# A change to a kernel

A Trainium2 kernel in raw Bass. Each change is traced through the code before it is run; then its result is given, and at the end why.

## The inputs

From the reference program:

~~~python
D_MODEL = 1024
BATCH = 1
SEQ = 256
DEPTH = 2
MIX_WIDTH = D_MODEL
RWKV_WIDTH = MIX_WIDTH // 2
HEAD_SIZE = 64
RWKV_HEADS = RWKV_WIDTH // HEAD_SIZE
DECAY_LORA = 64
AAA_LORA = 64
MV_LORA = 32
GATE_LORA = 128
RWKV_COLS = 3 * RWKV_WIDTH + DECAY_LORA + AAA_LORA + GATE_LORA
POOL_WIDTH = MIX_WIDTH - RWKV_WIDTH
POOL_WINDOWS = (2, 4, 8, 16)
POOL_GROUP = POOL_WIDTH // len(POOL_WINDOWS)
IN_COLS = RWKV_COLS + POOL_WIDTH
GN_EPS = 64e-5
NORM_EPS = 1e-6
N_KEYS = 128
N_EXPERTS = N_KEYS * N_KEYS
PEER_HEADS = 8
PEER_QDIM = 256
PEER_HALF = PEER_QDIM // 2
PEER_TOPK = 16
TOK_BLOCK = 128
N_A_LAYERS = DEPTH // 2
N_B_LAYERS = DEPTH - N_A_LAYERS
D_RNN = D_MODEL
LRU_HEADS = 4
LRU_BLOCK = D_RNN // LRU_HEADS
CONV_WIDTH = 4
LRU_C = 8.0
MLA_HEADS = 16
QK_NOPE = 64
QK_ROPE = 32
V_HEAD = 64
Q_LORA = 384
KV_LORA = 256
ROPE_THETA = 10000.0
Q_BLOCK = 128
ATTN_SCALE = 1.0 / math.sqrt(QK_NOPE + QK_ROPE)
N_EXPERTS_2 = N_KEYS * N_KEYS
PEER_HALF_2 = PEER_QDIM // 2
def setup_inputs(seed=0):
    out = dict(first_inputs(seed))
    for name, value in second_inputs(seed + 1).items():
        if name != "x":
            out[name + "_2"] = value
    return out
def setup_inputs(seed=0):
    import zlib
    import numpy as np
    out = dict(_drawn_inputs(seed))
    spreads = {}
    factors = {'ln1_g': 4.77,
     'w_up': 5.05,
     'a0': 3.014,
     'a_up': 3.254,
     'vres_down': 5.455,
     'vres_mu': 6.845,
     'vres_v0': 5.183,
     'vres_up': 5.301,
     'k_k': 43.416,
     'k_a': 4.692,
     'r_k': 3.383,
     'lnx_g': 23.485,
     'lnx_b': 21.514,
     'pool_scale': 5.471,
     'ln2_g': 3.833,
     'lnf_g': 3.636,
     'norm_mix_g_2': 2.712,
     'norm_ffn_g_2': 3.09,
     'lru_ba_2': 8.0,
     'lru_bx_2': 5.598,
     'kv_ada_b_2': 5.929,
     'kv_norm_g_2': 8.0,
     'mla_kv_latent_g_2': 7.328,
     'mla_q_latent_g_2': 8.0,
     'final_g_2': 7.761}
    for name, (base, spread) in spreads.items():
        noise = np.random.default_rng([zlib.crc32(name.encode()), seed]).standard_normal(out[name].shape)
        drawn = base * np.exp(spread * noise) if base else spread * noise
        out[name] = __import__('jax').numpy.asarray(drawn.astype(out[name].dtype))
    for name, factor in factors.items():
        out[name] = (out[name] * factor).astype(out[name].dtype)
    return out
~~~

## The kernel

This version passes the check below. Parts that the changes do not touch are left out, as marked.

~~~python
from contextlib import ExitStack, contextmanager
import numpy as np
import concourse.bass as bass
from concourse import mybir
F32 = mybir.dt.float32
F32R = mybir.dt.float32r
U32 = mybir.dt.uint32
I32 = mybir.dt.int32
ALU = mybir.AluOpType
ACT = mybir.ActivationFunctionType
AX = mybir.AxisListType
P = 128
T = 256
D = 1024
DC = D // P
TT = T // P
# ... lines 17 to 20 left out
HEADS = 8
TOPK = 16
KEYS = 128
EXPERTS = KEYS * KEYS
GN_EPS = 64e-5
EPS = 1e-6
# ... lines 27 to 32 left out
RAW = 4
# ... lines 34 to 54 left out
_cols("cq_g", 3)
_cols("freq", 1)
# ... lines 57 to 95 stand in the diff
              "Z0", "X1", "XT1", "Z1", "X2", "XT2", "Gm", "Z2", "X3", "XT3", "Z3", "X4", "XT4", "Z4", "XT5",
              "XA", "U0", "RpT", "Q", "W", "Y"):
    PRODUCTS += [(_name, 0), (_name, 1)]
BY_ACT = ("At", "Bt", "Kt", "Vt", "Gm", "XA", "U0")
NTH = {p: n for n, p in enumerate(PRODUCTS)}
# ... lines 101 to 112 left out
    turns = (count - k) // 4
# ... lines 114 to 121 left out
class Seen:
    def __init__(self, eng, chain):
        self.eng, self.chain_sem, self.base, self.here = eng, chain, {}, None
    def __call__(self, sem, k=1):
# ... lines 126 to 128 left out
        else:
            i, per, got = self.here
            got[sem.name] = got.get(sem.name, 0) + k
            at = self.base.get(sem.name, 0) + got[sem.name]
            self.eng.wait_ge(sem, at if i is None else i * per[sem.name] + at)
# ... lines 134 to 138 left out
    def link(self, ins, sem=None):
        sem = sem or self.chain_sem
        ins.then_inc(sem, 1)
        self(sem)
    @contextmanager
    def loop(self, turns, per):
        per = {s.name: k for s, k in per.items()}
        with self.eng.Fori(0, turns) as i:
            self.here = (i, per, {})
            yield i
            got = self.here[2]
        assert got == per, (got, per)
        self.here = None
        for s, k in per.items():
            self.base[s] = self.base.get(s, 0) + turns * k
def build(nc, x_in_dram, w_tiles, u_tiles, v_tiles, params, consts, lora, lru_w, mla_w, mla_uv, keys_t, pool_inv,
          positions, out):
    with ExitStack() as ctx:
        def sb(name, shape, dt=F32):
            return ctx.enter_context(nc.sbuf_tensor(name, shape, dt))
        def sem(name):
            return ctx.enter_context(nc.semaphore(name))
        arena = sb("arena", [P, KEYS * T])
        raw = sb("raw", [P, RAW, D])
        t_hi = sb("t_hi", [P, SPL, D], F32R)
# ... lines 164 to 168 left out
        cst = sb("cst", [P, 4, P])
        mods = sb("mods", [P, 2, 48])
# ... lines 171 to 177 stand in the diff
        ident, ones, head_ones, iota = (cst[:, k, :] for k in range(4))
        def pcol(name):
            a, n = PCOLS[name]
            return par[:, a:a + n]
        def carve(spec):
            at, got = 0, {}
            for name, shape in spec:
                size = int(np.prod(shape))
                v = arena[:, at:at + size]
                if len(shape) > 1:
                    names = " ".join(f"a{k}" for k in range(len(shape)))
                    v = v.rearrange(f"p ({names}) -> p {names}", **{f"a{k}": s for k, s in enumerate(shape)})
                got[name] = v
# ... lines 191 to 197 stand in the diff
                    ("a", quad), ("gate", quad), ("K", quad), ("R", quad), ("bonus", quad), ("y", quad),
                    ("lora", (20, P)), ("masks", (NCONST, CH)), ("pa", (4, T + 16)), ("pb", (4, T + 16)),
                    ("inv", quad)])
        wide = carve([("w", (DC, T))])["w"]
# ... lines 202 to 217 left out
        def ml_at(name):
            return {"uq": DC * T + 7 * T}[name]
        choice = [("s2", (P,)), ("cand", (HEADS, 256)), ("c2", (256,)), ("eq", (HEADS // 2, TOPK, TOPK)),
# ... lines 221 to 227 stand in the diff
                    ("sc", (TT, 16, P)), *choice])
        sum_sb = carve([("w", (DC, T)), ("keys", (16, P)), ("sum", (TT, D))])["sum"]
        oh1 = sb("oh1", [P, 2, 4, P])
# ... lines 231 to 236 stand in the diff
                     "Gm", "XA", "U0", "RpT", "Q"):
# ... lines 238 to 242 left out
        for k, c in enumerate(pair_at):
            c.update(A=chunks_of(rk["A"], k), B=chunks_of(rk["B"], k), K=chunks_of(rk["K"], k),
                     R=chunks_of(rk["R"], k), V=chunks_of(rk["rw"][:, 8:12, :], k))
        wa_hi, wa_lo = h_hi, h_lo
        def pair_bank(bank):
            return ps[:, bank, :].rearrange("p (j g k) -> p j g k", j=2, g=G4)
        loaded = [sem(f"loaded{k}") for k in range(RAW)]
        hi_done = sem("hi_done")
        lo_done = sem("lo_done")
        tile_used = sem("tile_used")
        taken = sem("taken")
        par_in = sem("par_in")
# ... lines 255 to 261 stand in the diff
        squares = sem("squares")
        sumsq = sem("sumsq")
        ms_ready = sem("ms_ready")
        root = sem("root")
        normed = sem("normed")
        h_up = sem("h_up")
        h_split = sem("h_split")
# ... lines 269 to 312 left out
        chosen = sem("chosen")
# ... lines 314 to 316 left out
        hot = sem("hot")
        gates_t = sem("gates_t")
        gated = sem("gated")
        wah = sem("wah")
# ... lines 321 to 327 left out
        def _(sp):
# ... lines 329 to 344 stand in the diff
                    elif source == "u":
                        src = u_tiles[bass.ds(s0 * KEYS + k, 1)].rearrange("a p n -> p (a n)")
                    else:
                        src = v_tiles[s0, :, bass.ds(k, 1), :].rearrange("p a n -> p (a n)")
                    sp.dma_start(raw[:, slot, :], src).then_inc(loaded[slot], 16)
# ... lines 350 to 353 left out
            sp.wait_ge(fin, 1)
            sp.dma_start(out, wide).then_inc(out_done, 16)
            sp.wait_ge(out_done, 16)
        @block.gpsimd
        def _(pool):
            seen = Seen(pool, chains["pool"])
            def pooling(l):
                pool.wait_ge(small_in, SMALL[f"mix{l}"])
# ... lines 362 to 366 left out
                bufs = [pa, pb]
                for k, win in enumerate(WINDOWS):
                    src, dst, back = bufs[k % 2], bufs[(k + 1) % 2], win // 2
                    seen.link(pool.tensor_tensor(dst[:, k:, 16:], src[:, k:, 16:], src[:, k:, 16 - back:16 + T - back],
                                                 ALU.add))
                    seen.link(pool.tensor_tensor(dst[:, k, 16:], dst[:, k, 16:], rk["inv"][:, k, :], ALU.mult))
                    last = pool.tensor_tensor(dst[:, k, 16:], dst[:, k, 16:], z[:, 14 + k, 1:], ALU.subtract)
# ... lines 374 to 379 stand in the diff
                if l < 2:
                    pool.dma_start(rk["lora"], lora[l]).then_inc(small_in, 16)
                    for h in (0, CH):
# ... lines 383 to 388 stand in the diff
                else:
                    a = ml_at("uq")
                    pool.dma_start(arena[:, a:a + 64 * P].rearrange("p (m k) -> p m k", k=P), mla_w).then_inc(small_in, 16)
                    pool.dma_start(ml["uv"], mla_uv).then_inc(small_in, 16)
                    pool.dma_start(ml["posi"].bitcast(I32), positions[0:1, :].broadcast_to([P, T])).then_inc(small_in, 16)
                    for tt in range(TT):
                        pool.dma_start(ml["posqi"][:, tt:tt + 1].bitcast(I32),
# ... lines 396 to 406 stand in the diff
                act.copy(t_hi[:, j % SPL, :], raw[:, j % RAW, :]).then_inc(hi_done, 1)
            def uppers(name):
                tiles_in_loops(act, *SEGS[name][:2], lambda n, j, k, i: upper(n, j, i, name))
            def project(name, take_out):
                first, count = SEGS[name][:2]
                upper(first, first, None, name)
                upper(first + 1, first + 1, None, name)
                def step(n, j, k, i):
                    upper(n, j, i, name)
                    take_out(k, j % 2).then_inc(taken, 1)
                tiles_in_loops(act, first + 2, count - 2, step)
                for k in (count - 2, count - 1):
                    act.wait_ge(tile_used, first + k + 1)
# ... lines 420 to 435 stand in the diff
            def modulate(shift):
                seen(normed)
                for c in range(DC):
                    ins = act.activation(wide[:, c, :], wide[:, c, :], ACT.Identity, bias=shift[:, c:c + 1],
                                         scale=gain[:, c:c + 1])
                seen.link(ins)
                ins = act.copy(h_hi[:, :, :], wide)
                ins.then_inc(h_up, 1)
            def split_upper(ready, k=1):
                seen(ready, k)
                act.copy(h_hi[:, :, :], wide).then_inc(h_up, 1)
            def rwkv(l):
                rw = rk["rw"]
                project(f"in{l}", lambda k, b: act.copy(rk["z"][:, at(k), 1:], ps[:, b:b + 1, 0:T]))
                seen(shifted)
                act.activation(rw[0:64, 12, :], rw[0:64, 12, :], ACT.Tanh).then_inc(lora_in, 1)
                act.activation(rw[:, 13, :], rw[:, 13, :], ACT.Sigmoid).then_inc(lora_in, 1)
                seen(lora_mm)
                for g in range(G4):
                    lo, hi = ps[:, 2 + g // 2, (g % 2) * T:(g % 2 + 1) * T], ps[:, 4 + g // 2, (g % 2) * T:(g % 2 + 1) * T]
                    d = act.activation(rk["dec"][:, g, :], lo, ACT.Sigmoid, bias=pcol(f"w0{l}")[:, g:g + 1])
                    act.activation(rk["a"][:, g, :], hi, ACT.Sigmoid, bias=pcol(f"a0{l}")[:, g:g + 1])
                for g in range(G4):
                    ins = act.copy(rk["gate"][:, g, :], ps[:, 6 + g // 2, (g % 2) * T:(g % 2 + 1) * T])
                if l:
                    for g in range(G4):
                        ins = act.activation(rk["tmp"][:, g, :], ps[:, g // 2, (g % 2) * T:(g % 2 + 1) * T], ACT.Sigmoid,
                                             bias=pcol("vres_v0")[:, g:g + 1])
                seen.link(ins)
                act.activation(rk["dec"], rk["dec"], ACT.Exp, scale=-DECAY).then_inc(lora_out, 1)
                seen(hsum)
                act.activation(rk["tmp"].rearrange("p (b g) t -> p b (g t)", b=2), ps[:, 2:4, :], ACT.Sqrt)\
                    .then_inc(hroot, 1)
                chunks(l)
                seen(hsum_in, 4)
                act.activation(rk["tmp"], rk["tmp"], ACT.Sqrt).then_inc(hroot, 1)
                seen(hsum, 3)
                split_upper(mix_ready)
            def chunks(l):
                def out_of(name, k):
                    act.wait_ge(pe_blk, l * PAIR_STEPS + NTH[name, k] + 1)
                    act.copy(pair_at[k][name], pair_bank(NTH[name, k] % 8)).then_inc(blk_copied, 1)
# ... lines 478 to 480 left out
            def lru():
# ... lines 482 to 485 left out
                act.activation(lr["sp"][:, 1, :], lr["sp"][:, 1, :], ACT.Ln, bias=ones[:, 0:1]).then_inc(sp_b, 1)
# ... lines 487 to 499 left out
            def attention():
# ... lines 501 to 507 left out
                for _ in range(2):
                    seen(ms_ready)
                    act.activation(ml["rinv"], ml["rinv"], ACT.Sqrt).then_inc(root, 1)
# ... lines 511 to 527 left out
            def peer(l):
                project(f"q{l}", lambda k, b: act.copy(tk["q"][:, at(k), :], ps[:, b:b + 1, 0:T]))
                for tt in range(TT):
                    for b in range(4):
                        seen(score_mm)
                        act.copy(tk["sc"][:, tt, 4 * b:4 * b + 4, :].rearrange("p a k -> p (a k)"),
# ... lines 534 to 544 stand in the diff
                for tt in range(TT):
                    b = STEPS * tt + SOFT + 3
                    in_loops(act, name, a, b, step)
                    a = b
                    seen(sm_in)
                    act.activation(tk["e"][:, 2], tk["e"][:, 2], ACT.Exp).then_inc(sm_exp, 1)
                in_loops(act, name, a, SC_SLOT + 2, step)
                seen(ranked)
                in_loops(act, name, SC_SLOT + 2, TK_SLOT + 2, step)
                act.wait_ge(sel_ready, TT * (l + 1))
# ... lines 555 to 578 stand in the diff
                    attention()
# ... lines 580 to 591 left out
        def _(dve):
            seen = Seen(dve, chains["dve"])
# ... lines 594 to 600 stand in the diff
                tiles_in_loops(dve, *SEGS[name][:2], lambda n, j, k, i: lower(n, j, name))
            def at(k):
                return bass.ds(k, 1) if not isinstance(k, int) else slice(k, k + 1)
            def add_products(name, gate):
                first, count = SEGS[name][:2]
                lower(first, first, name)
                lower(first + 1, first + 1, name)
                def take_out(k, b):
                    return stt(x[:, k, :], ps[:, b, 0:T], gate[:, k:k + 1], x[:, k, :], ALU.mult, ALU.add)
                for k in range(2, count):
                    lower(first + k, first + k, name)
                    take_out(k - 2, (first + k) % 2).then_inc(taken, 1)
                for k in (count - 2, count - 1):
                    dve.wait_ge(tile_used, first + k + 1)
# ... lines 615 to 624 stand in the diff
                ts(ms_all, ps[:, 2, 0:T], 1.0 / D, EPS, ALU.mult, ALU.add).then_inc(ms_ready, 1)
                seen(root)
                link(dve.reciprocal(rinv_all, rinv_all))
                return tts(wide, x[:, :, :], rinv_all.unsqueeze(1).broadcast_to([P, DC, T]), ALU.mult)
            def norm(g, scale):
                link(stt(gain[:, :], scale, 1.0, g, ALU.add, ALU.mult))
                norm_x().then_inc(normed, 1)
                split_lower()
            def split_lower():
                seen(h_up)
                tts(h_lo[:, :, :], wide, h_hi[:, :, :].bitcast(F32), ALU.subtract).then_inc(h_split, 1)
            def rwkv(l):
# ... lines 637 to 642 left out
                dve.wait_ge(taken, TAKEN[name] + count)
# ... lines 644 to 666 left out
                dec, Pc, Pinv, Pprev = rk["dec"], rk["Pc"], rk["Pinv"], rk["Pprev"]
# ... lines 668 to 671 left out
                link(dve.memset(starts(dec)[:, :, 0:1], 0.0))
# ... lines 673 to 678 stand in the diff
                link(ts(tmp, tmp, 1e-12, None, ALU.max))
                link(dve.reciprocal(tmp, tmp))
# ... lines 681 to 689 left out
                link(tts(rk["R"], r, Pc, ALU.mult))
                seen(hsum)
# ... lines 692 to 697 stand in the diff
                SU, SL, IU, M1T, M1 = (masks[:, 4 + k, :] for k in range(5))
                bc = lambda m: m.unsqueeze(1).unsqueeze(1).broadcast_to([P, 2, G4, CH])
# ... lines 700 to 705 left out
                def added(name, k, to, plus):
                    tts(pair_at[k][to], product(name, k), plus, ALU.add).then_inc(blk_out, 1)
                for k in both:
                    masked("LT", k, "LT", SU)
                for k in both:
# ... lines 711 to 715 left out
                    tts(c["XTa"], c["XTa"], bc(eye), ALU.add).then_inc(blk_out, 1)
# ... lines 717 to 742 left out
                def read_out(k):
                    cp(chunks_of(rk["y"], k), pair_bank(NTH["Y", k] % 8)).then_inc(state_out, 1)
# ... lines 745 to 934 left out
            def choose(l):
# ... lines 936 to 941 left out
                for tt in range(TT):
                    for k in range(STEPS):
# ... lines 944 to 969 left out
                        else:
# ... lines 971 to 973 left out
                            tts(e[:, 2], e[:, 2], tk["den"][:, 1, :].unsqueeze(2).broadcast_to([P, HEADS, TOPK]),
                                ALU.mult).then_inc(chosen, 1)
# ... lines 976 to 980 left out
            def gates(l):
                def hots(g, b):
                    cols = bass.ds(g * 4, 4) if not isinstance(g, int) else slice(4 * g, 4 * g + 4)
                    tts(oh1[:, b], iota.unsqueeze(1).broadcast_to([P, 4, P]),
                        sel[:, 0, cols].unsqueeze(2).broadcast_to([P, 4, P]), ALU.is_equal)
                    for q in range(4):
                        col = lambda w: sel[:, w, bass.ds(g * 4 + q, 1)] if not isinstance(g, int) \
                            else sel[:, w, 4 * g + q:4 * g + q + 1]
# ... lines 989 to 997 stand in the diff
                hots(0, 0)
                with seen.loop(n // 2 - 1, {gates_t: 2}) as i:
                    hots(i * 2 + 1, 1)
                    seen(gates_t)
                    gate(i * 2, 0)
                    hots(i * 2 + 2, 0)
                    seen(gates_t)
                    gate(i * 2 + 1, 1)
                hots(n - 1, 1)
                seen(gates_t)
                gate(n - 2, 0)
                seen(gates_t)
                gate(n - 1, 1)
            def experts_out(l):
# ... lines 1012 to 1025 stand in the diff
                for tt in range(TT):
                    for half in range(2):
# ... lines 1028 to 1033 left out
                                  x[:, 2 * m + c, :], ALU.mult, ALU.add)
                if l in (1, 3):
# ... lines 1036 to 1050 stand in the diff
                        lru()
                add_products(("out0", "out1", "lout", "wo")[l], mods[:, l % 2, 16:24])
# ... lines 1053 to 1061 stand in the diff
                    g = pcol("lnf_g" if l == 1 else "final_g")
                    for c in range(DC):
# ... lines 1064 to 1067 left out
        def _(pe):
            seen = Seen(pe, None)
            mm = pe.matmul
# ... lines 1071 to 1077 stand in the diff
                    hi = t_hi[:, j % SPL, :].rearrange("p (c m) -> p c m", c=DC)
                    lo = t_lo[:, j % SPL, :].rearrange("p (c m) -> p c m", c=DC)
                    for c in range(DC):
                        mm(o, hi[:, c, :], h_hi[:, c, :], start=(c == 0), stop=False)
                        mm(o, hi[:, c, :], h_lo[:, c, :], start=False, stop=False)
                        ins = mm(o, lo[:, c, :], h_hi[:, c, :], start=False, stop=(c == DC - 1))
                    ins.then_inc(tile_used, 1)
                if TAKEN[name] == 0:
                    step(first, first, 0, None)
# ... lines 1087 to 1106 stand in the diff
                for c in range(n):
                    ins = mm(ps[:, 2, 0:T], ones, src[:, c, :], start=(c == 0), stop=(c == n - 1))
                ins.then_inc(sumsq, 1)
            def head_sum(src, bank, wait=True):
# ... lines 1111 to 1116 left out
            def rwkv(l):
                rw, lw = rk["rw"], rk["lora"]
                products(f"in{l}")
                pe.wait_ge(small_in, SMALL[f"mix{l}"])
# ... lines 1121 to 1126 left out
                if l:
                    pe.wait_ge(taken, TAKEN["in1"] + 19)
                    for m in range(4):
                        ins = mm(ps[:, m // 2, (m % 2) * T:(m % 2 + 1) * T], lw[:, 12 + m, :], rw[:, 14, :],
                                 start=True, stop=True)
# ... lines 1132 to 1137 stand in the diff
                    if name in BY_ACT:
# ... lines 1139 to 1141 left out
                def of_chunk(name, k, j, terms):
                    bank = pair_bank(NTH[name, k] % 8)
# ... lines 1144 to 1315 left out
            def peer(l):
                products(f"q{l}")
                pe.wait_ge(keys_in, 16 * (l + 1))
                pe.wait_ge(taken, TAKEN[f"q{l}"] + 16)
                for tt in range(TT):
                    for b in range(4):
                        if tt:
                            seen(score_out)
                        for k in range(4):
                            hp = 4 * b + k
                            ins = mm(ps[:, 2 + b, k * P:(k + 1) * P], tk["q"][:, hp, tt * P:(tt + 1) * P],
# ... lines 1327 to 1374 stand in the diff
                    for tt in range(TT):
# ... lines 1376 to 1383 left out
                    ins.then_inc(tile_used, 1)
# ... lines 1385 to 1387 left out
                for m in range(4):
                    for c in range(2):
                        for tt in range(TT):
                            ins = pe.transpose(ps[:, [6, 7, 0, 1][m], c * T + tt * P:c * T + (tt + 1) * P],
                                               sum_sb[:, tt, (2 * m + c) * P:(2 * m + c + 1) * P], ident)
# ... lines 1393 to 1404 stand in the diff
                if l < 2:
                    rwkv(l)
                elif l == 2:
# ... lines 1408 to 1439 left out
    return np.stack([np.asarray(m, np.float32) for m in out], axis=1)
# ... lines 1441 to 1465 left out
    for n, src in (("conv_b", "lru_conv_b_2"), ("ba", "lru_ba_2"), ("bx", "lru_bx_2"), ("lam", "lru_lambda_2")):
# ... lines 1467 to 1522 left out
    return {"x_in": xt, "w_tiles": w, "u_tiles": u, "v_tiles": v, "params": par, "consts": _constants(),
            "lora": lora, "lru_w": lru, "mla_w": mla, "mla_uv": uv, "keys_t": keys, "pool_inv": inv,
            "positions": np.asarray(i["positions_2"])}
# ... lines 1526 to 1536 left out
~~~

## The check

Each version is built for the chip and then run in the instruction-level simulator with its race detector on. The run must end, and the outputs must be finite and agree with the reference within bounds. A version can fail by a data race, a semaphore race, a deadlock, NaN or inf, wrong values, a read of memory that it has not written, or a refusal by the build. The simulator fills memory that was never written with NaN and refuses most reads of bytes that still belong to an earlier tile.

## Change 1, to the kernel above

~~~diff
--- before.py
+++ after.py
@@ -57,39 +57,42 @@
 _cols("sign", 1)
 NPAR = sum(k for _, k in PCOLS.values())
 SEGS = {}
+FIRST = 16
+ADA = {}
 def _plan():
     n = w = 0
     for l in range(4):
         mix = [[("in0", 18), ("out0", 8)], [("in1", 19), ("out1", 8)],
                [("lgate", 8), ("lrec", 8), ("lout", 8)],
                [("dkv", 4), ("dq", 3), ("wo", 8)]][l]
-        for name, count in [("ada0", 48)] * (l == 0) + mix + [(f"q{l}", 16)]:
+        if l == 0:
+            ADA[0] = (w, 48)
+            w += 48
+        for name, count in mix + [(f"q{l}", 16)]:
             SEGS[name] = (n, count, "w", w)
             n, w = n + count, w + count
         SEGS[f"u{l}"] = (n, KEYS, "u", l)
         n += KEYS
         if l < 3:
-            count = 48 + 16 * (l == 2)
-            SEGS[f"ada{l + 1}"] = (n, count, "w", w)
-            n, w = n + count, w + count
+            ADA[l + 1] = (w, 48 + 16 * (l == 2))
+            w += ADA[l + 1][1]
         SEGS[f"v{l}"] = (n, KEYS, "v", l)
         n += KEYS
     return w
 NW = _plan()
 TAKEN = {}
-WHOLE = {}
-_e = _w = 0
+_e = 0
 for _name in SEGS:
-    TAKEN[_name], WHOLE[_name] = _e, _w
-    if _name.startswith("ada"):
-        _w += SEGS[_name][1]
-    elif _name[0] != "v":
+    TAKEN[_name] = _e
+    if _name[0] != "v":
         _e += SEGS[_name][1]
+TURNED = [6, 12, 18, 26]
+FOLDED = [0, 4, 10, 16, 24]
 RANK_KEYS, PAIRS, RANK_PAIRS, SOFT, LOOK_UP, CHOSEN = 0, 16, 18, 34, 35, 47
 STEPS = 48
-ROWS = [0, 6, 12, 18]
 SMALL = {"mix0": 64, "mix1": 128, "mix2": 144, "mix3": 224}
 HSPLIT = {"ffn0": 3, "ffn1": 6, "ffn2": 9, "ffn3": 13}
+EB = 4
 NCONST = 14
 PRODUCTS = []
 for _name in ("LT", "L", "L2T", "T1T", "T2T", "At", "Bt", "Kt", "Vt",
@@ -171,7 +174,7 @@
         mod_kv = sb("mod_kv", [P, 16])
         gain = sb("gain", [P, DC])
         c_act = sb("c_act", [P, 2, DC])
-        mod_row = sb("mod_row", [1, D])
+        acc = sb("acc", [P, D])
         v_first = sb("v_first", [P, G4, T])
         sel = sb("sel", [P, 3, T])
         ps = ctx.enter_context(nc.psum_tensor("ps", [P, 8, 512], F32))
@@ -191,7 +194,17 @@
                 at += size
             assert at <= KEYS * T, at
             return got
-        act_all = arena[:, :].rearrange("p (e t) -> p e t", t=T)
+        act_at = arena[:, :].rearrange("p (b q e t) -> p b q e t", b=KEYS // EB, e=EB, t=4)
+        act_quads = arena[:, :].rearrange("p (b q x) -> p b q x", b=KEYS // EB, x=4 * EB)
+        def act_slot(k, i):
+            if i is None:
+                return act_at[:, k // EB, :, k % EB, :]
+            return act_at[:, bass.ds(i + k // EB, 1), :, k % EB, :].rearrange("p b q t -> p (b q) t")
+        def act_quad(g):
+            return act_quads[:, :, g, :] if isinstance(g, int) \
+                else act_quads[:, :, bass.ds(g, 1), :].rearrange("p b q x -> p b (q x)")
+        def by_quads(v):
+            return v.rearrange("p (q t) -> p q t", t=4)
         quad = (G4, T)
         rk = carve([("A", quad), ("B", quad), ("z", (19, T + 1)), ("rw", (15, T)), ("dec", quad), ("d1", quad),
                     ("Pinv", quad), ("Pprev", quad), ("kk", quad), ("kp", quad), ("tmp", quad), ("Pc", quad),
@@ -221,7 +234,7 @@
                   ("val", (16, TOPK)), ("idx", (16, TOPK)), ("idf", (16, TOPK)), ("cs", (HEADS, TOPK)),
                   ("ci", (HEADS, TOPK)), ("hat", (2, HEADS, TOPK)), ("hatu", (2, HEADS, TOPK)),
                   ("e", (3, HEADS, TOPK)), ("den", (2, HEADS))]
-        TK_SLOT = KEYS - -(-sum(int(np.prod(shape)) for _, shape in choice) // T)
+        TK_SLOT = (KEYS - -(-sum(int(np.prod(shape)) for _, shape in choice) // T)) // EB * EB
         SC_SLOT = TK_SLOT - TT * 16 * P // T
         assert SC_SLOT > STEPS + PAIRS + 2 and TK_SLOT > TT * STEPS + 6
         tk = carve([("w", (DC, T)), ("keys", (16, P)), ("q", (16, T)), ("gap", (SC_SLOT * T - 8192,)),
@@ -231,6 +244,10 @@
         ms_all = oh1[:, 0, 0:2, :].rearrange("p a k -> p (a k)")
         rinv_all = oh1[:, 0, 2:4, :].rearrange("p a k -> p (a k)")
         oh2 = sb("oh2", [P, 2, 4, P])
+        fold_bufs = [v[:, :, :, :].rearrange("p a q k -> p (a q k)") for v in (oh1, oh2)]
+        early_bufs = [rk[n].rearrange("p g t -> p (g t)") for n in ("K", "R", "bonus", "Pprev")]
+        early_accs = [rk["y"].rearrange("p g t -> p (g t)"), acc[:, :], fold_bufs[1], fold_bufs[0]]
+        first_accs = [rk[n].rearrange("p g t -> p (g t)") for n in ("a", "gate")]
         pair_blocks += [v.rearrange("p q k -> p (q k)").rearrange("p (j g k) -> p j g k", j=2, g=G4)
                         for v in (oh1[:, 0], oh1[:, 1], oh2[:, 0], oh2[:, 1])]
         for name in ("LT", "L2T", "T1T", "T2T", "At", "Bt", "Kt", "Vt", "Xa", "Xb", "XTa", "XTb", "Z",
@@ -255,7 +272,9 @@
         x_in = sem("x_in")
         small_in = sem("small_in")
         c_ready = sem("c_ready")
-        row_out = sem("row_out")
+        folded = sem("folded")
+        ada_in = [sem(f"ada_in{k}") for k in range(4)]
+        acc_ready = sem("acc_ready")
         row_turned = sem("row_turned")
         mod_ready = sem("mod_ready")
         chains = {e: sem(f"chain_{e}") for e in ("act", "dve", "pool")}
@@ -329,16 +348,16 @@
             sp.dma_start(par[:, :], params).then_inc(par_in, 16)
             sp.dma_start(cst[:, :, :], consts[:, 0:4, :]).then_inc(par_in, 16)
             sp.dma_start(x[:, :, :], x_in_dram).then_inc(x_in, 16)
+            for k in range(FIRST):
+                if k >= RAW:
+                    sp.wait_ge(folded, k - RAW + 1)
+                sp.dma_start(raw[:, k % RAW, :], w_tiles[ADA[0][0] + k]).then_inc(loaded[k % RAW], 16)
             for name, (first, count, source, s0) in SEGS.items():
                 def load(n, j, k, i, name=name, source=source, s0=s0):
-                    if j >= RAW:
-                        last = name
-                        if i is None and n - RAW < SEGS[name][0]:
-                            last = [s for s in SEGS if SEGS[s][0] <= n - RAW][-1]
-                        if last.startswith("ada"):
-                            sp.wait_ge(tile_used, n - RAW + 1)
-                        else:
-                            sp.wait_ge(lo_done, n + (1 - RAW - WHOLE[last]))
+                    if i is None and n < RAW:
+                        sp.wait_ge(folded, FIRST - RAW + n + 1)
+                    else:
+                        sp.wait_ge(lo_done, n - RAW + 1)
                     slot = j % RAW
                     if source == "w":
                         src = w_tiles[bass.ds(s0 + k, 1)].rearrange("a p n -> p (a n)")
@@ -374,6 +393,33 @@
                     if k < len(WINDOWS) - 1:
                         seen.link(last)
                 last.then_inc(pool_ready, 1)
+            arrived = [0] * len(ada_in)
+            def fold(l, first, count, bufs, accs, acc_free):
+                def fetch(t):
+                    pool.dma_start(bufs[t % len(bufs)], w_tiles[ADA[l][0] + first + t]).then_inc(ada_in[t % len(bufs)], 16)
+                for t in range(len(bufs)):
+                    fetch(t)
+                for t in range(count):
+                    g, kc = divmod(t, 8)
+                    b = t % len(bufs)
+                    if kc == 0:
+                        acc_free(g)
+                    arrived[b] += 16
+                    pool.wait_ge(ada_in[b], arrived[b])
+                    into = accs[g % len(accs)]
+                    c = c_act[:, l // 2, kc:kc + 1].broadcast_to([P, D])
+                    if kc == 0:
+                        seen.link(pool.tensor_tensor(into, bufs[b], c, ALU.mult))
+                    else:
+                        seen.link(pool.tensor_tensor(bufs[b], bufs[b], c, ALU.mult))
+                        ins = pool.tensor_tensor(into, into, bufs[b], ALU.add)
+                        seen.link(ins, *([acc_ready] if kc == 7 else []))
+                    if t + len(bufs) < count:
+                        fetch(t + len(bufs))
+            def fold_early():
+                pool.wait_ge(c_ready, 2)
+                pool.wait_ge(folded, 4)
+                fold(0, FIRST, 32, early_bufs, early_accs, lambda g: pool.wait_ge(h_split, 1) if g == 3 else None)
             for l in range(4):
                 if l:
                     seen(arena_free)
@@ -383,6 +429,8 @@
                         pool.dma_start(rk["masks"][h:h + CH], consts[h:h + CH, 0:NCONST, h:h + CH])\
                             .then_inc(small_in, 16)
                     pool.dma_start(rk["inv"], pool_inv).then_inc(small_in, 16)
+                    if l == 0:
+                        fold_early()
                     pooling(l)
                 elif l == 2:
                     pool.dma_start(lr["wts"], lru_w).then_inc(small_in, 16)
@@ -396,11 +444,14 @@
                                        positions[0:1, tt * P:(tt + 1) * P].rearrange("a p -> p a")).then_inc(small_in, 16)
                 pool.wait_ge(h_split, HSPLIT[f"ffn{l}"])
                 pool.dma_start(tk["keys"], keys_t[l]).then_inc(keys_in, 16)
+                if l < 3:
+                    fold(l + 1, 0, ADA[l + 1][1], fold_bufs, [acc[:, :]],
+                         lambda g: pool.wait_ge(row_turned, TURNED[l] + g))
         @block.scalar
         def _(act):
             seen = Seen(act, chains["act"])
             def upper(n, j, i, name):
-                turn = (j // RAW + 1) if i is None else i + (j // RAW + 1)
+                turn = (j // RAW + 1 + FIRST // RAW) if i is None else i + (j // RAW + 1 + FIRST // RAW)
                 act.wait_ge(loaded[j % RAW], turn * 16)
                 if j >= SPL:
                     act.wait_ge(tile_used, n - SPL + 1)
@@ -420,16 +471,6 @@
                     take_out(k, (first + k) % 2).then_inc(taken, 1)
             def at(k):
                 return bass.ds(k, 1) if not isinstance(k, int) else slice(k, k + 1)
-            def rows(l):
-                first, count = SEGS[f"ada{l}"][:2]
-                def take_out(g):
-                    act.wait_ge(tile_used, first + 8 + g * 8)
-                    if not (l == 0 and isinstance(g, int)):
-                        act.wait_ge(row_turned, g + ROWS[l])
-                    act.copy(mod_row[0:1, :], ps[0:1, 6:8, :].rearrange("p a k -> p (a k)")).then_inc(row_out, 1)
-                take_out(0)
-                with act.Fori(1, count // 8) as g:
-                    take_out(g)
             def norm():
                 seen(ms_ready)
                 act.activation(rinv_all, ms_all, ACT.Sqrt).then_inc(root, 1)
@@ -534,11 +575,11 @@
                                  ps[:, 2 + b, :]).then_inc(score_out, 1)
                 name = f"u{l}"
                 first = SEGS[name][0]
-                def gelu(k, b):
-                    act.activation(act_all[:, at(k), :], ps[:, b:b + 1, 0:T], ACT.Gelu).then_inc(taken, 1)
+                def gelu(k, i, b):
+                    act.activation(act_slot(k, i), by_quads(ps[:, b, 0:T]), ACT.Gelu).then_inc(taken, 1)
                 def step(n, j, k, i):
                     upper(n, j, i, name)
-                    gelu(k - 2, j % 2)
+                    gelu(j - first - 2, i, j % 2)
                 upper(first, first, None, name)
                 upper(first + 1, first + 1, None, name)
                 a = 2
@@ -555,24 +596,21 @@
                 in_loops(act, name, TK_SLOT + 2, KEYS, step)
                 for k in (KEYS - 2, KEYS - 1):
                     act.wait_ge(tile_used, first + k + 1)
-                    gelu(k, (first + k) % 2)
-                if l < 3:
-                    rows(l + 1)
+                    gelu(k, None, (first + k) % 2)
                 name = f"v{l}"
                 first = SEGS[name][0]
                 act.wait_ge(gated, (T // 4) * (l + 1))
-                def upper_gated(k, j):
-                    act.copy(wa_hi[:, j % 4:j % 4 + 1, :], act_all[:, at(k), :]).then_inc(wah, 1)
+                def upper_gated(k, i, j):
+                    act.copy(by_quads(wa_hi[:, j % 4, :]), act_slot(k, i)).then_inc(wah, 1)
                 def step(n, j, k, i):
                     upper(n, j, i, name)
-                    upper_gated(k + 1, j + 1)
-                upper_gated(0, first)
+                    upper_gated(j - first + 1, i, j + 1)
+                upper_gated(0, None, first)
                 tiles_in_loops(act, first, KEYS - 1, step)
                 upper(first + KEYS - 1, first + KEYS - 1, None, name)
             act.wait_ge(par_in, 32)
             act.activation(c_act[:, 0, :], pcol("c0"), ACT.Silu).then_inc(c_ready, 1)
             act.activation(c_act[:, 1, :], pcol("c1"), ACT.Silu).then_inc(c_ready, 1)
-            rows(0)
             for l in range(4):
                 if l == 3:
                     modulate_for("kv")
@@ -594,7 +632,7 @@
             link = seen.link
             tts, ts, stt, cp = dve.tensor_tensor, dve.tensor_scalar, dve.scalar_tensor_tensor, dve.tensor_copy
             def lower(n, j, name):
-                dve.wait_ge(hi_done, n + (1 - WHOLE[name]))
+                dve.wait_ge(hi_done, n + 1)
                 tts(t_lo[:, j % SPL, :], raw[:, j % RAW, :], t_hi[:, j % SPL, :].bitcast(F32),
                     ALU.subtract).then_inc(lo_done, 1)
             def lowers(name):
@@ -615,10 +653,38 @@
                     take_out(k, (first + k) % 2).then_inc(taken, 1)
                 dve.wait_ge(taken, TAKEN[name] + count)
             def modulation(l):
-                dve.wait_ge(row_turned, ROWS[l] + SEGS[f"ada{l}"][1] // 8)
+                dve.wait_ge(row_turned, TURNED[l])
                 if l == 3:
                     tts(mod_kv[:, :], ps[:, 5, 48:64], pcol("kv_ada_b"), ALU.add)
                 link(tts(mods[:, l % 2, :], ps[:, 5, 0:48], pcol(f"ada_b{l}"), ALU.add), mod_ready)
+            def fold_first(a, b):
+                for k in range(a, b):
+                    dve.wait_ge(loaded[k % RAW], 16 * (k // RAW + 1))
+                    g, kc = divmod(k, 8)
+                    into, c = first_accs[g], c_act[:, 0, kc:kc + 1]
+                    if kc == 0:
+                        link(ts(into, raw[:, k % RAW, :], c, None, ALU.mult), folded)
+                    else:
+                        link(stt(into, raw[:, k % RAW, :], c, into, ALU.mult, ALU.add), folded)
+            def first_norm():
+                dve.wait_ge(x_in, 16)
+                tts(wide, x[:, :, :], x[:, :, :], ALU.mult).then_inc(squares, 1)
+                dve.wait_ge(c_ready, 2)
+                fold_first(0, 4)
+                seen(sumsq)
+                ts(ms_all, ps[:, 2, 0:T], 1.0 / D, EPS, ALU.mult, ALU.add).then_inc(ms_ready, 1)
+                fold_first(4, 7)
+                seen(root)
+                link(dve.reciprocal(rinv_all, rinv_all))
+                link(tts(wide, x[:, :, :], rinv_all.unsqueeze(1).broadcast_to([P, DC, T]), ALU.mult))
+                fold_first(7, FIRST)
+                dve.wait_ge(row_turned, 2)
+                link(tts(mods[:, 0, 0:16], ps[:, 5, 0:16], pcol("ada_b0")[:, 0:16], ALU.add))
+                stt(gain[:, :], mods[:, 0, 8:16], 1.0, pcol("mix_g0"), ALU.add, ALU.mult).then_inc(normed, 1)
+                split_lower()
+            def late_modulation():
+                dve.wait_ge(row_turned, 6)
+                tts(mods[:, 0, 16:48], ps[:, 0, 16:48], pcol("ada_b0")[:, 16:48], ALU.add)
             def norm_x():
                 tts(wide, x[:, :, :], x[:, :, :], ALU.mult).then_inc(squares, 1)
                 seen(sumsq)
@@ -673,6 +739,8 @@
                 flat = lambda b: b.rearrange("p g t -> p (g t)")
                 link(dve.tensor_tensor_scan(flat(Pc), flat(dec), flat(tmp2), 0.0, ALU.mult, ALU.add))
                 link(dve.reciprocal(Pinv, Pc))
+                if l == 0:
+                    dve.wait_ge(acc_ready, FOLDED[1])
                 dve.memset(starts(Pprev)[:, :, 0:1], 1.0)
                 link(cp(starts(Pprev)[:, :, 1:], starts(Pc)[:, :, 0:CH - 1]))
                 seen(hroot)
@@ -692,6 +760,8 @@
                 link(tts(rk["bonus"].rearrange("p (b g) t -> p b (g t)", b=2), ps[:, 4:6, :],
                          v.rearrange("p (b g) t -> p b (g t)", b=2), ALU.mult))
                 dve.wait_ge(pool_ready, l + 1)
+                if l == 0:
+                    late_modulation()
                 link(dve.memset(states, 0.0), blocks_in)
                 masks = rk["masks"]
                 eye = masks[:, 0, :]
@@ -989,9 +1059,9 @@
                         ins = ts(oh2[:, b, q, :], iota, col(1), col(2), ALU.is_equal, ALU.mult)
                     ins.then_inc(hot, 1)
                 def gate(g, b):
-                    view = act_all[:, :, bass.ds(g * 4, 4)] if not isinstance(g, int) else act_all[:, :, 4 * g:4 * g + 4]
-                    view = view.rearrange("p e t -> p t e")
-                    return tts(view, ps[:, b, :].rearrange("p (t e) -> p t e", t=4), view, ALU.mult).then_inc(gated, 1)
+                    view = act_quad(g)
+                    return tts(view, ps[:, b, :].rearrange("p (b x) -> p b x", x=4 * EB), view, ALU.mult)\
+                        .then_inc(gated, 1)
                 dve.wait_ge(sel_ready, TT * (l + 1))
                 dve.wait_ge(taken, TAKEN[f"u{l}"] + KEYS)
                 n = T // 4
@@ -1012,14 +1082,14 @@
                 name = f"v{l}"
                 first = SEGS[name][0]
                 g2 = mods[:, l % 2, 40:48]
-                def lower_gated(k, j):
+                def lower_gated(k, s, i, j):
                     dve.wait_ge(wah, k + (1 + KEYS * l))
-                    tts(wa_lo[:, j % 4:j % 4 + 1, :], act_all[:, at(k), :], wa_hi[:, j % 4:j % 4 + 1, :].bitcast(F32),
+                    tts(by_quads(wa_lo[:, j % 4, :]), act_slot(s, i), by_quads(wa_hi[:, j % 4, :].bitcast(F32)),
                         ALU.subtract).then_inc(wal, 1)
                 def step(n, j, k, i):
                     lower(n, j, name)
-                    lower_gated(k + 1, j + 1)
-                lower_gated(0, first)
+                    lower_gated(k + 1, j - first + 1, i, j + 1)
+                lower_gated(0, 0, None, first)
                 tiles_in_loops(dve, first, KEYS - 1, step)
                 lower(first + KEYS - 1, first + KEYS - 1, name)
                 dve.wait_ge(tile_used, first + KEYS)
@@ -1036,15 +1106,15 @@
                     link(ins)
                 return ins
             dve.wait_ge(par_in, 32)
-            modulation(0)
             for l in range(4):
-                if l == 0:
-                    dve.wait_ge(x_in, 16)
                 if l == 3:
                     norm(pcol("kv_g"), mod_kv[:, 8:16])
                     attention()
                 else:
-                    norm(pcol(f"mix_g{l}"), mods[:, l % 2, 8:16])
+                    if l == 0:
+                        first_norm()
+                    else:
+                        norm(pcol(f"mix_g{l}"), mods[:, l % 2, 8:16])
                     if l < 2:
                         rwkv(l)
                     else:
@@ -1053,9 +1123,9 @@
                 norm(pcol(f"ffn_g{l}"), mods[:, l % 2, 32:40])
                 lowers(f"q{l}")
                 choose(l)
-                gates(l)
                 if l < 3:
                     modulation(l + 1)
+                gates(l)
                 ins = experts_out(l)
                 if l == 1 or l == 3:
                     link(norm_x())
@@ -1071,7 +1141,7 @@
             def products(name, a=0, b=None):
                 first, count = SEGS[name][:2]
                 def step(n, j, k, i):
-                    pe.wait_ge(lo_done, n + (1 - WHOLE[name]))
+                    pe.wait_ge(lo_done, n + 1)
                     if not (TAKEN[name] == 0 and i is None and k < 2):
                         pe.wait_ge(taken, k + (TAKEN[name] - 1))
                     o = ps[:, j % 2, 0:T]
@@ -1087,20 +1157,10 @@
                     step(first + 1, first + 1, 1, None)
                     a = 2
                 in_loops(pe, name, a, b or count, step)
-            def modulate(l, n, j, kc, g, i):
-                turn = (j // RAW + 1) if i is None else i * 2 + (j // RAW + 1)
-                pe.wait_ge(loaded[j % RAW], turn * 16)
-                if kc == 0 and not (isinstance(g, int) and g == 0):
-                    turn_row(l, g - 1)
-                for half in range(2):
-                    ins = mm(ps[0:1, 6 + half, :], c_act[:, l // 2, kc:kc + 1],
-                             raw[:, j % RAW, half * 512:(half + 1) * 512], start=(kc == 0), stop=(kc == DC - 1))
-                ins.then_inc(tile_used, 1)
-            def turn_row(l, g):
-                pe.wait_ge(row_out, g + (ROWS[l] + 1))
+            def column_sums(src, bank, g):
                 for m in range(8):
-                    o = ps[:, 5, 8 * g + m:8 * g + m + 1] if isinstance(g, int) else ps[:, 5, bass.ds(g * 8 + m, 1)]
-                    ins = mm(o, mod_row[0:1, m * P:(m + 1) * P], ones[0:1, 0:1], start=True, stop=True)
+                    ins = mm(ps[:, bank, 8 * g + m:8 * g + m + 1], src[:, m * P:(m + 1) * P], ones[:, 0:1],
+                             start=True, stop=True)
                 ins.then_inc(row_turned, 1)
             def sum_squares(src, n):
                 seen(squares)
@@ -1132,6 +1192,10 @@
                 ins.then_inc(lora_mm, 1)
                 head_sum(rk["d1"], 2)
                 head_sum(rk["tmp"], 4)
+                if l == 0:
+                    for g in range(2, 6):
+                        seen(acc_ready)
+                        column_sums(early_accs[g - 2], 0, g)
                 both = (0, 1)
                 seen(blocks_in)
                 def after(name, k):
@@ -1327,48 +1391,45 @@
                                      tk["keys"][:, hp, :], start=True, stop=True)
                         ins.then_inc(score_mm, 1)
                 seen(score_out, 4)
+                marks = [(STEPS * tt + CHOSEN + 2, "chosen", tt) for tt in range(TT)]
+                if l < 3:
+                    groups = ADA[l + 1][1] // 8
+                    marks += [(18 + (96 // (groups - 1)) * g, "modulation", g) for g in range(groups)]
                 a = 0
-                for tt in range(TT):
-                    b = STEPS * tt + CHOSEN + 2
+                for b, what, k in sorted(marks):
                     products(f"u{l}", a, b)
                     a = b
+                    if what == "modulation":
+                        seen(acc_ready)
+                        column_sums(acc, 5, k)
+                        continue
                     seen(chosen)
                     for w in range(3):
-                        ins = pe.transpose(ps[:, 6 + tt, w * P:(w + 1) * P], tk["e"][:, w].rearrange("p h k -> p (h k)"), ident)
+                        ins = pe.transpose(ps[:, 6 + k, w * P:(w + 1) * P], tk["e"][:, w].rearrange("p h k -> p (h k)"), ident)
                     ins.then_inc(chosen_t, 1)
                 products(f"u{l}", a)
                 pe.wait_ge(taken, TAKEN[f"u{l}"] + KEYS)
-                turns = T // 32
-                ada, tiles = SEGS[f"ada{l + 1}"][:2] if l < 3 else (0, 0)
                 def gate(b):
                     for q in range(4):
-                        ins = mm(ps[:, b, q * P:(q + 1) * P], oh1[:, b, q, :], oh2[:, b, q, :], start=True, stop=True)
+                        ins = mm(ps[:, b, :].rearrange("p (e t) -> p e t", t=4)[:, :, q], oh1[:, b, q, :], oh2[:, b, q, :],
+                                 start=True, stop=True)
                     ins.then_inc(gates_t, 1)
                 for q in range(8):
                     seen(hot)
                     if q >= 2:
                         seen(gated)
                     gate(q % 2)
-                    if tiles:
-                        modulate(l + 1, ada + q, ada + q, q, 0, None)
-                with_tiles = tiles // 8 - 1 if tiles else 0
-                for n, some in ((with_tiles, True), (turns - 1 - with_tiles, False)):
-                    if n == 0:
-                        continue
-                    with seen.loop(n, {hot: 8, gated: 8}) as i:
-                        for q in range(8):
-                            seen(hot)
-                            seen(gated)
-                            gate(q % 2)
-                            if some:
-                                modulate(l + 1, ada + 8 + q + i * 8, ada + 8 + q, q, i + 1, i)
+                with seen.loop(T // 32 - 1, {hot: 8, gated: 8}):
+                    for q in range(8):
+                        seen(hot)
+                        seen(gated)
+                        gate(q % 2)
                 seen(gated, 2)
-                if tiles:
-                    turn_row(l + 1, tiles // 8 - 1)
-                    pe.wait_ge(mod_ready, l + 2)
+                if l < 3:
+                    pe.wait_ge(mod_ready, l + 1)
                 first = SEGS[f"v{l}"][0]
                 def step(n, j, k, i):
-                    pe.wait_ge(lo_done, n + (1 - WHOLE[f"v{l}"]))
+                    pe.wait_ge(lo_done, n + 1)
                     pe.wait_ge(wal, k + (1 + KEYS * l))
                     b = j % 4
                     one, last = (i is None and k == 0), (i is None and k == KEYS - 1)
@@ -1393,12 +1454,20 @@
                     ins.then_inc(moe_t, 1)
             pe.wait_ge(par_in, 32)
             seen(c_ready, 2)
-            for k in range(8):
-                modulate(0, k, k, k, 0, None)
-            with pe.Fori(0, 5) as i:
-                for k in range(8):
-                    modulate(0, 8 + k + i * 8, 8 + k, k, i + 1, i)
-            turn_row(0, 5)
+            for l in range(4):
+                if l == 0:
+                    sum_squares(wide, DC)
+                    for g in range(2):
+                        pe.wait_ge(folded, 8 * g + 8)
+                        column_sums(first_accs[g], 5, g)
+                    seen(h_split)
+                    rwkv(0)
+                    seen(h_split)
+                    products("out0")
+                    sum_squares(wide, DC)
+                    seen(h_split)
+                    peer(0)
+                    continue
             for l in range(4):
                 sum_squares(wide, DC)
                 seen(h_split)
~~~

### Trace

1. The hunks in order.
- Plan: ada tiles leave SEGS for `ADA`; `WHOLE` and `ROWS` go, `TURNED`, `FOLDED`, `EB`, `FIRST` come.
- Allocations: `mod_row` out, `acc` [P, D] in. The arena's activation view becomes (block, quad, e, t).
- `fold_bufs`, `early_bufs`, `early_accs`, `first_accs` alias rk areas, oh1, oh2.
- Semaphores: `row_out` out; `folded`, `ada_in`, `acc_ready` in.
- SP: 16 first ada tiles, then the stream with new waits.
- Pool: `fold` and `fold_early`.
- ACT: `rows` removed, turn offset by 4, gelu and gated copies use the new view.
- DVE: `fold_first`, `first_norm`, `late_modulation`; modulation moves before gates.
- PE: `column_sums` into bank 5 or bank 0; marks inside u; gates lose the ada work; the main sequence gains a loop.

2. Segment numbers: in0 0..17, out0 18..25, q0 26..41, u0 42..169, v0 170..297, in1 from 298. TAKEN: in0 0, out0 18, q0 26, u0 42, v0 170, in1 170.

3. SP first tiles: k=4 waits `folded` 1, k=15 waits 12; DVE's `fold_first` increments `folded` once per tile and reads `raw[:, k % RAW, :]`. Stream tile n=0 waits folded 13, n=3 waits 16, n=4 waits lo_done 1. ACT waits loaded[0] at (0 + 1 + 4) * 16 = 80: four first loads plus this one. Counts agree. How `tiles_in_loops` peels its first trips is left out.

4. First adaLN groups. `into` is rk a for g=0 and gate for g=1. PE waits `folded` 8 and 16, then sums columns into bank 5, columns 0..15. Does ACT overwrite a or gate too early? ACT writes them after `seen(lora_mm)`, which PE raises later in its own order, and matmuls complete in program order. DVE reads `ps[:, 5, 0:16]` after row_turned 2 and before normed; PE needs h_split before rwkv touches bank 5. Closed.

5. Early fold on Pool: 32 tiles, four groups, buffers K, R, bonus, Pprev, each with its own `ada_in`. For t=0 the wait is 16 on ada_in0; at t=4 it is 32; at t=28 it is 128. Each refill follows a `seen.link` on the reader of that buffer, so Pool's own completion is awaited. g=3 writes oh1, where ms_all and rinv_all live; `pool.wait_ge(h_split, 1)` follows DVE's last read of rinv_all. DVE's Pprev write waits `acc_ready` 4, and the printed R and bonus writes come after it. The K write is in left-out lines and is not guessed at. PE's four sums take acc_ready 1..4, giving row_turned 6. DVE's `late_modulation` waits for 6 before it raises `blocks_in`, so oh1 and oh2 are not reused by the pair blocks, nor y written by `read_out`, before the sums. Closed on printed lines.

6. Later folds: layer 0's peer has ada1, groups=6, marks at 18, 37, 56, 75, 94, 113. Pool's acc_free(g) waits row_turned 6+g, and PE's sum g raises it to 7+g. Six sums give 12 = TURNED[1]. `modulation(1)` waits 12, so every fold into oh1 and oh2 is finished before `hots(0, 0)`. With modulation(0) gone, mod_ready is 1 after it, and PE waits l+1 = 1. For l=2, groups=8, the step is 96 // 7 = 13 and the last mark is 109; 18+8 = 26 = TURNED[3]. Closed.

7. Gate layout. The PE output is `[:, :, q]` of (e, t=4), so column e*4+q holds key e, token q. The arena quad is b*(q)*(e t) with x = 4*(e % 4)+t, and bank column b*16+x equals 4*e+t. They match. act_slot(k) uses block k//4 and e=k%4, which requires loop trips of four tiles and phases counted from `first`; `j - first` supplies that. The output is fp32 with a step of 4 elements, inside one bank: legal, only slower. Gate is a DVE op with one PSUM input. Closed.

8. PE main sequence. After the c_ready wait there is a first `for l in range(4):` whose l == 0 body runs sum_squares, two column_sums, h_split, rwkv(0), out0, sum_squares, peer(0), then `continue`. Trips l=1, 2, 3 do nothing. Then the unchanged context line `for l in range(4):` starts again at l=0 with `sum_squares(wide, DC)`, `seen(h_split)` and `if l < 2: rwkv(l)`. Is the second l=0 skipped anywhere? The printed body has no such test. The hunk header counts 12 old and 20 new lines: 3 context, 14 added, 3 context, so both loop headers are real.

9. PE therefore issues layer 0 twice while SP, ACT, DVE and Pool issue each layer once. Does the repeat stop at its first wait? `seen(squares)` takes the next increment, which DVE gives in layer 1's `norm`. The sum goes out, ms_ready, root and normed follow, and `seen(h_split)` is met by layer 1's split. PE then enters `products("in0")`, n=0: `pe.wait_ge(lo_done, n + 1)` asks for 1 when lo_done is already 298 or more. The taken wait is skipped for k<2 and asks for k-1 afterwards, against at least 170. Nothing holds PE.

10. Meanwhile ACT, past modulate's h_up, runs `upper(298, ...)` for in1 and writes t_hi. Its condition, `tile_used` >= 298 - SPL + 1, was met by layer 0. DVE, past the same h_split, runs lower(298) and writes t_lo. PE's repeat reads `t_hi[:, j % SPL, :]` and `t_lo[:, j % SPL, :]` for j=0, 1, 2 and so on, through every slot, with no wait on hi_done or lo_done of tiles 298 onward. In the correct flow lo_done 299 orders these; in the repeat no wait does. That is a read against a write of the same SBUF bytes with no order.

11. The same holds in PSUM. The repeat's first tile raises tile_used to 299. ACT, in project("in1"), takes that as tile 298 being done and copies bank `j % 2` out. PE's repeat continues through banks 0 and 1 on taken thresholds met long ago, so it writes a bank that ACT reads. The Trainium skill's PSUM page says that such an access in one bank and quadrant raises a collision and is not arbitrated.

12. If these overlaps were passed over, PE would be one layer behind the others and would end waiting for increments that no engine issues. That hang, and the wrong values before it, come later than step 10.

13. Ranking: the folds, counts and layout close. The duplicated layer 0 on PE is certain from the printed loops. Its first consequence is unordered access to t_hi, t_lo and banks 0 and 1 as layer 1 starts, ahead of the hang. The forecast is a data race; a hang is the nearest alternative.

Verdict before the run: it fails with a data race (chance of passing: 3 in 100).

### Result

The version failed with a data race.

~~~text
RaceCondition: Single-core race (core 0)
READ(t_hi) without proper synchronization with prior op WRITE(t_hi) which is Activation instruction #663, but this READ is only synchronized with Activation instructions through #662.
Prior Instruction I-2984 : ACT TensorCopy wait:S[tile_used]>=297 out=[dt.float32r@t_hi_set:[[2048, 128], [1, 1024]]] in=[dt.float32@raw_set+2048:[[4096, 128], [1, 1024]]]  update:S[hi_done]++1
Current Instruction I-14332 :  PE Matmult wait:S[lo_done]>=1 out=[dt.float32@ps_set:[[4096, 128], [1, 256]]] in=[dt.float32r@h_hi_set:[[2048, 128], [1, 256]], dt.float32r@t_hi_set:[[2048, 128], [1, 128]]] start_tensor_calc=True stop_tensor_calc=False tile_size=(128, 128) tile_position=(0, 0) 
~~~

## Trying a fix

Step 10 found this. PE's `lo_done` >= 1 is repeated tile 0 of in0; ACT's `tile_used` >= 297 and `raw_set+2048` fit tile 298, t_hi slot 0. One PE loop must issue layer 0 once; merging keeps both first sums before `h_split` and reuses the working layer body.

~~~diff
--- before.py
+++ after.py
@@ -1456,19 +1456,9 @@
             seen(c_ready, 2)
             for l in range(4):
+                sum_squares(wide, DC)
                 if l == 0:
-                    sum_squares(wide, DC)
                     for g in range(2):
                         pe.wait_ge(folded, 8 * g + 8)
                         column_sums(first_accs[g], 5, g)
-                    seen(h_split)
-                    rwkv(0)
-                    seen(h_split)
-                    products("out0")
-                    sum_squares(wide, DC)
-                    seen(h_split)
-                    peer(0)
-                    continue
-            for l in range(4):
-                sum_squares(wide, DC)
                 seen(h_split)
                 if l < 2:
~~~

PE now issues each layer once, so tile 298 is read only after `lo_done` reaches 299, and `row_turned` still gets 2 before DVE's first modulation. The patch adds no storage and no semaphore. The left-out layer body served layer 0 before the change and likely still does. The main risk is a second fault hidden in the early fold, the later folds or the new gate layout, since the run stopped before most of them mattered. Chance of passing: 87 in 100.

The patched version passed the check.

The pass confirms the merged loop in the simulator; the patched version was not run on a chip. It cures the fault and gives up only PE's repeated work. Merging is not the only cure: two loops with the second over `range(1, 4)` would also issue layer 0 once (not run). "the run stopped before most of them mattered" is too strong: tile 298 follows layer 0's early fold, ada1 fold and gates. The ada2 and ada3 folds, the gates of layers 1 to 3 and the comparison of outputs were still to come. The patch rests on layer-body lines left out.

## Why change 1 failed

A wait for at least a count orders what follows only after the increments that it counts. On PE's second pass `pe.wait_ge(lo_done, n + 1)` with n = 0 counts only tile 0's increment, so it does not order PE after the write of tile 298 into the same slot. Before the change the single layer loop issued each tile's products once, under that tile's own count. The Trainium skill's overview says that engines run independently and unsynced access to the same memory is a real hazard, so a chip is exposed too.

The trace in hindsight. The forecast was right. Step 8 decided it by finding the second layer loop, and steps 9 and 10 named the very pair, `t_hi` and `lo_done` 1. Step 12 is false in "would be one layer behind the others": PE could not get through the repeated layer. Its `rwkv(0)` asks `seen(acc_ready)` for an 11th increment after 4 + 6 = 10, and Pool starts layer 1's fold only at `h_split` 6, when it stands at 4, so PE would stop there at the latest (not run). The bank 0 and 1 overlap of step 11 is likely but is not in the message. Steps 3 and 5 left doubts on left-out lines, the loop peeling and the K write; the pass of the patched version settles them for the simulator only.

To carry over. When a change pulls one iteration of an engine's layer loop out in front, check that the remaining loop skips it. Waits on absolute counts such as `lo_done` >= 1 are already met on a second pass and hold nothing back.
